# A change to a kernel

A Trainium2 kernel in raw Bass. Each change is traced through the code before it is run; then its result is given, and at the end why.

## The inputs

From the reference program:

~~~python
D_MODEL = 1024
BATCH = 1
SEQ = 256
DEPTH = 1
N_MEM = 256
D_FF = 2816
NORM_EPS = 1e-6
NEG_INF = -1e30
FORCE_SCORE = 1e4
NSA_HEADS = 8
NSA_GROUPS = 2
NSA_HPG = NSA_HEADS // NSA_GROUPS
NSA_HEAD_DIM = 64
CMP_BLOCK = 32
CMP_STRIDE = 16
CMP_HIDDEN = 256
SEL_BLOCK = 64
SEL_TOPK = 16
WINDOW = 512
WIN_QBLOCK = 128
SEL_QCHUNK = 16
REL_BUCKETS = 32
REL_MAX_DIST = 128
DN_HEADS = 4
DN_HEAD_DIM = 128
DN_CONV = 4
DN_CHUNK = 64
X_HEADS = 4
X_HEAD_DIM = 128
N_BRANCH = 3
NSA_Q = NSA_HEADS * NSA_HEAD_DIM
NSA_KV = NSA_GROUPS * NSA_HEAD_DIM
DN_W = DN_HEADS * DN_HEAD_DIM
X_W = X_HEADS * X_HEAD_DIM
IN_SPLITS = (NSA_Q, 6 * NSA_KV, 3 * NSA_HEADS, 3 * DN_W, DN_HEADS, DN_HEADS, DN_W, X_W)
IN_WIDTH = NSA_Q + 6 * NSA_KV + 3 * NSA_HEADS + 3 * DN_W + 2 * DN_HEADS + DN_W + X_W
DEPTH_2 = 2
D_CONV = D_MODEL // 2
D_POOL = D_MODEL // 2
CONV_K = 31
POOL_WINDOWS = (2, 4, 8, 16)
N_POOL_GROUPS = len(POOL_WINDOWS)
POOL_GROUP = D_POOL // N_POOL_GROUPS
N_BRANCHES = 2
def setup_inputs(seed=0):
    out = dict(first_inputs(seed))
    for name, value in second_inputs(seed + 1).items():
        if name != "x":
            out[name + "_2"] = value
    return out
def setup_inputs(seed=0):
    import zlib
    import numpy as np
    out = dict(_drawn_inputs(seed))
    spreads = {}
    factors = {'ffn1_pre_norm': 2.872,
     'ffn1_post_norm': 4.124,
     'cmp_pos_k': 8.0,
     'dn_out_norm': 3.703,
     'mem_norm': 8.0,
     'mix_post_norm': 4.019,
     'ffn2_pre_norm': 4.852,
     'ffn2_post_norm': 6.469,
     'mixer_norm_g_2': 5.493,
     'b_ada_2': 3.068,
     'conv_b_2': 8.0,
     'conv_ln_g_2': 8.0,
     'conv_ln_b_2': 8.0,
     'b_conv_out_2': 8.0,
     'pool_scale_2': 3.626,
     'ffn_norm_g_2': 3.329,
     'b_router_group_2': 8.0,
     'b_router_expert_2': 8.0}
    for name, (base, spread) in spreads.items():
        noise = np.random.default_rng([zlib.crc32(name.encode()), seed]).standard_normal(out[name].shape)
        drawn = base * np.exp(spread * noise) if base else spread * noise
        out[name] = jnp.asarray(drawn.astype(out[name].dtype))
    for name, factor in factors.items():
        out[name] = (out[name] * factor).astype(out[name].dtype)
    return out
~~~

## The kernel

This version passes the check below. Parts that the changes do not touch are left out, as marked.

~~~python
from contextlib import ExitStack
import numpy as np
import concourse.bass as bass
from concourse import mybir
from concourse.alu_op_type import AluOpType as ALU
F32 = mybir.dt.float32
F32R = mybir.dt.float32r
BF16 = mybir.dt.bfloat16
ACT = mybir.ActivationFunctionType
X_AXIS = mybir.AxisListType.X
P = 128
T = 256
# ... lines 13 to 20 left out
AHEAD = 4
ADA_RING = 4
ADA_TILES = 48
NEG = -1e30
HEADS, GROUPS, HPG, DH = 8, 2, 4, 64
CMP_BLOCK, CMP_STRIDE, CMP_HIDDEN = 32, 16, 256
NCMP = T // CMP_STRIDE - 1
NCMP0 = 7
BUCKETS, MAX_DIST = 32, 128
BROW = 384
DNH = 4
LEVELS = 7
LAYERS = 2
EXPERTS, EGROUPS, EPG, EH = 32, 4, 8, 256
PAIRS = EXPERTS // 2
SLOTS = P // 2
CAPACITY = SLOTS
CONV_K = 31
WINDOWS = (2, 4, 8, 16)
IN_W = 3864
def columns(widths):
    out, at = {}, 0
    for name, n in widths:
        out[name] = (at, at + n)
        at += n
    return out, at
CONST_W = [("ident", P), ("upper", P), ("levels", LEVELS * P),
           ("onehot", BROW), ("maskrow", BROW), ("has_block", QT), ("iota4", 4), ("iota8", 8),
           ("inv_count", len(WINDOWS) * 16), ("slots", 64)]
CONST, NCONST = columns(CONST_W)
LAYER_W = [("norm", DC), ("b_ada", 48), ("conv_w", 4 * CONV_K), ("conv_b", 4), ("ln_g", 4), ("ln_b", 4),
           ("b_out", DC), ("pool_scale", DC), ("ffn_norm", DC), ("router", DC * 36), ("router_b", 36)]
PARAM_W = [("ffn1_pre", DC), ("ffn1_post", DC), ("mix_pre", DC), ("mix_post", DC), ("ffn2_pre", DC),
           ("ffn2_post", DC), ("mem_norm", DC), ("final", DC), ("dn_conv", 48), ("dn_norm", 1),
           ("a_log", DNH), ("dt_bias", DNH), ("w_small", DC * 32), ("w2k", 2 * DH), ("w2v", 2 * DH),
           ("posk", 16), ("posv", 16), ("rel", P)]
PARAM_W += [(f"{n}{l}", w) for l in range(LAYERS) for n, w in LAYER_W]
PARAM, NPARAM = columns(PARAM_W)
NFIRST = PARAM["norm0"][0]
def swiglu_order(n):
    out = [("g", 0), ("u", 0)]
    for f in range(1, n):
        out += [("g", f), ("u", f), ("d", f - 1)]
    return out + [("d", n - 1)]
GU_D = [("gu", 0), ("gu", 1), ("gu", 2), ("gu", 3), ("gu", 4), ("d", 0), ("d", 1), ("gu", 5), ("gu", 6), ("d", 2),
        ("gu", 7), ("d", 3)]
def moe_order():
    out = [("gu", 0, k) for k in range(8)]
    for p in range(1, PAIRS):
        out += [(what, p if what == "gu" else p - 1, k) for what, k in GU_D]
    return out + [("d", PAIRS - 1, k) for k in range(4)]
MOE_ORDER = {t: n for n, t in enumerate(moe_order())}
def moe_place(what, p, k):
    return MOE_ORDER[(what, p, k)]
FOURS = PAIRS // 2
MOE_TURN = 48
def moe_events(event):
    def turn(p):
        d, scatter, gather = p >= 1, p >= 2, p // 2 + 1 < FOURS
        event("gu", p, 0)
        if p == 0:
            event("rest", 0, 1)
        event("gu", p, 1)
        if d:
            event("T", p - 1, 0)
        event("gu", p, 2)
        if p == 0:
            event("rest", 0, 2)
        event("gu", p, 3)
        event("V", p, 0)
        if scatter:
            for j in range(3):
                event("S", p - 2, j)
        event("gu", p, 4)
        if d:
            event("d", p - 1, 0)
            event("d", p - 1, 1)
        if gather:
            event("G", p, 0)
        event("gu", p, 5)
# ... lines 101 to 110 stand in the diff
            event("Y", p - 1, 1)
    for c in range(DC):
        event("first", 0, c)
    event("rest", 0, 0)
    for p in range(PAIRS):
        turn(p)
    event("T", PAIRS - 1, 0)
    event("d", PAIRS - 1, 0)
    event("d", PAIRS - 1, 1)
    event("S", PAIRS - 2, 0)
    event("S", PAIRS - 2, 1)
    event("Y", PAIRS - 1, 0)
    event("S", PAIRS - 2, 2)
    event("d", PAIRS - 1, 2)
    event("d", PAIRS - 1, 3)
    event("Y", PAIRS - 1, 1)
    for j in range(3):
        event("S", PAIRS - 1, j)
G_ALL = DC + 2 * (PAIRS - 2)
G_ACT_ALL, G_DVE_ALL = DC // 2 + 2 * (PAIRS - 2), DC // 2
S_PART = ((0, 3), (3, 6), (6, 8))
CHOSEN = (0, 1, 2, 5)
S_LAST = [(PAIRS - 2, DC // 2 - 1)] + [(PAIRS - 1, m) for m in (1, 3, 5)]
def stream():
    out = [("ffn1", w, True) for w in swiglu_order(FC)]
    out += [("memk", m, True) for m in range(4)] + [("memv", m, True) for m in range(4)]
    out += [("dn", m, True) for m in range(8)] + [("z", m, True) for m in range(4)]
    out += [("dv", m, True) for m in range(4)] + [("kv", m, True) for m in range(4)]
    out += [("v", m, True) for m in range(2)] + [("q", m, True) for m in range(4)]
    out += [("memq", m, True) for m in range(4)]
    out += [("w1", m, False) for m in range(8)]
    out += [("gate", m, True) for m in range(24)]
    out += [("branch", (m, b), True) for m in range(4) for b in range(3)]
    out += [("wout", m, True) for m in range(DC)]
    out += [("ffn2", w, True) for w in swiglu_order(FC)]
    for l in range(LAYERS):
        out += [(f"a{l}", m, True) for m in range(8)] + [(f"p{l}", m, True) for m in range(4)]
        out += [(f"G{l}", m, False) for m in range(16)]
        out += [(f"pool{l}", 0, True)] + [(f"conv{l}", m, True) for m in range(4)]
        out += [(f"wout{l}", m, True) for m in range(DC)]
        out += [(f"moe{l}", w, False) for w in moe_order()]
    return out
STREAM = stream()
SPLITS = [r for r, t in enumerate(STREAM) if t[2]]
NUMBER = {r: n for n, r in enumerate(SPLITS)}
START = {}
for _r, _t in enumerate(STREAM):
    START.setdefault(_t[0], _r)
SIDE, RING = RAW + 2, RAW + 2 + 2 * AHEAD
def of_experts(r):
    return STREAM[r][0].startswith("moe")
def last_split(l, j):
    return max(n for n, r in enumerate(SPLITS) if r < START[f"moe{l}"] and n % AHEAD == j)
def ring(l):
    first = START[f"moe{l}"] - 6 * EXPERTS * l
    out = [(first + j) % RAW for j in range(RAW)] + list(range(RAW, SIDE))
    for j in sorted(range(AHEAD), key=lambda j: last_split(l, j)):
        out += [SIDE + j, SIDE + AHEAD + j]
    return out
RINGS = [ring(l) for l in range(LAYERS)]
def slot_of(r):
    if of_experts(r):
        l = int(STREAM[r][0][-1])
        return RINGS[l][(r - START[f"moe{l}"]) % RING]
    return (r - 6 * EXPERTS * sum(r > START[f"moe{l}"] for l in range(LAYERS))) % RAW
SLOT = [slot_of(r) for r in range(len(STREAM))]
USES = [SLOT[:r + 1].count(SLOT[r]) for r in range(len(STREAM))]
BEFORE = [max((q for q in range(r) if SLOT[q] == SLOT[r]), default=None) for r in range(len(STREAM))]
SPLIT_AFTER = {}
for _l in range(LAYERS - 1):
    _end = START[f"moe{_l}"] + 6 * EXPERTS
    for _n in range(AHEAD):
        _n += NUMBER[_end]
        SPLIT_AFTER[_n] = max(r for r in range(_end) if SLOT[r] in (SIDE + _n % AHEAD, SIDE + AHEAD + _n % AHEAD))
LOOPED = {"ffn1": FC, "ffn2": FC}
PEELED = {"ffn1": 2, "ffn2": 1}
FIRST_F = {"ffn1": 0, "ffn2": FC}
TILES_OF = {"ffn1": 3 * FC, "ffn2": 3 * FC}
def moe_tile(l, what, p, k):
    return START[f"moe{l}"] + moe_place(what, p, k)
# ... lines 191 to 332 left out
    def event(what, n, part=None):
        if what == "token":
            TOKEN_BANK[n] = 1 - (last[0] if open_bank[0] is None else open_bank[0])
            last[0] = TOKEN_BANK[n]
        elif what == "out_low":
            transposing[0] = False
        elif what == "stream":
            stage, m, _ = STREAM[n]
            if part[0] == 0:
                if stage == "gate" and transposing[0]:
                    FILL_BANK[n] = 1
                elif stage == "w1":
                    FILL_BANK[n] = m // 4
                elif (stage, m) == ("v", 1):
                    FILL_BANK[n] = FILL_BANK[n - 1]
                else:
                    FILL_BANK[n] = 1 - last[0]
                last[0] = FILL_BANK[n]
            open_bank[0] = FILL_BANK[n] if not part[2] or (stage, m) == ("v", 0) else None
    mixer_events(event)
assign_banks()
def program(nc, wstream, ada_d, c_d, consts_d, params_d, x_d, mem_d, rows_d, out_d):
    with ExitStack() as ctx:
        sems = {}
        def s(name):
            name = SHARED.get(name, (name, 0))[0]
            if name not in sems:
                sems[name] = ctx.enter_context(nc.semaphore(name))
            return sems[name]
# ... lines 362 to 476 left out
        for r, (stage, what, _) in enumerate(STREAM):
            if stage.rstrip("01") in ("memk", "dn", "z", "dv", "q", "kv", "memq", "gate", "a", "p", "G") or (
# ... lines 479 to 482 left out
        def gather_read(eng, l, p):
            eng.wait_ge(s("g_high"), G_ACT_ALL * l + DC // 2 + 2 * p)
            eng.wait_ge(s("g_copy"), G_DVE_ALL * (l + 1))
# ... lines 486 to 599 left out
        def _(pe):
# ... lines 601 to 1110 left out
            for l in range(LAYERS):
# ... lines 1112 to 1122 left out
                for m in range(16):
                    feature_tile(START[f"G{l}"] + m, hhi, hlo, m % 4)
# ... lines 1125 to 1156 left out
                        mm.then_inc(s("ht_mm"), 1)
                hold(1, 16)
                pe.wait_ge(s("mask_ready"), l + 1)
                claim([1], "rank_read", l + 1)
                m0, m1 = rt[:, 384:416], rt[:, 416:448]
                pe.matmul(work[1][:, 0:32], upper, m0, start=True, stop=True)
                pe.matmul(work[1][:, 32:64], ones, m0, start=True, stop=False)
                pe.matmul(work[1][:, 32:64], upper, m1, start=False, stop=True)
                pe.matmul(work[1][:, 64:96], ones, m0, start=True, stop=False)
                pe.matmul(work[1][:, 64:96], ones, m1, start=False, stop=True).then_inc(s("rank_mm"), 1)
                claim(["acc"], "x_ready", 4 * (5 + 2 * l))
                clear([acc[:, b * 512:(b + 1) * 512] for b in range(4)])
                pe.wait_ge(s("flag_ready"), l + 1)
                claim(range(4), "y_low", 2 * PAIRS * (l + 1))
                with pe.If(pe.value_load(overflow[0:1, l:l + 1], min_val=0, max_val=1) > 0):
                    pe.wait_ge(s("norm_rstd"), RSTDS[k + 2])
                    for q in range(QT):
                        mm = pe.matmul(work[1][:, q * P:(q + 1) * P], spread(roots_of[:, 2 + q:3 + q], (P,), (0,)), ident,
                                       start=True, stop=True)
                    mm.then_inc(s(f"spare_up{l}"), 1)
                    with pe.Fori(0, EXPERTS) as u:
                        pe.wait_ge(s(f"spare_weights{l}"), along(3, u, 1))
                        for q in range(QT):
                            pe.matmul(work[1][:, q * P:(q + 1) * P], ones, var[:, q * P:(q + 1) * P],
                                      start=True, stop=True)
                        pe.wait_ge(s(f"spare_loaded{l}"), along(192, u, 192))
                        for bank in (2, 3):
                            for f in range(2):
                                for c in range(DC):
                                    w = gate2[:, 2 * c + bank - 2, f * P:(f + 1) * P]
                                    mm = pe.matmul(work[bank][:, f * T:(f + 1) * T], w, hf[:, c, :],
                                                   start=(c == 0), stop=(c == DC - 1))
                        mm.then_inc(s(f"spare_up{l}"), 1)
                        pe.wait_ge(s(f"spare_act{l}"), along(2, u, 2))
                        for f in range(2):
                            for m in range(DC):
                                mm = pe.matmul(acc_c[:, m, :], spare_d[:, f, m * P:(m + 1) * P], pair_b[:, f, :],
                                               start=False, stop=False, skip_group_check=True)
                        mm.then_inc(s(f"spare_free{l}"), 1)
                pe.wait_ge(s("slots_ready"), 4 * l + 1)
                base = PAIRS * l
                tok_hi = hhi[:, :, :].rearrange("p c t -> p (c t)")
                tok_lo = hlo[:, :, :].rearrange("p c t -> p (c t)")
                def gather(bank, c, sel, at=0):
                    for j, tok in enumerate((tok_hi, tok_lo)):
                        for q in range(QT):
                            mm = pe.matmul(work[bank][:, at:at + T], tok[:, q * D + c * P:q * D + (c + 1) * P],
                                           sel(q), start=(j + q == 0), stop=(j + q == 2), skip_group_check=True)
                    return mm
                def event(what, p, k):
                    if what == "first":
                        if k >= 4:
                            done = s("g_high") if k % 2 == 0 else s("g_copy")
                            pe.wait_ge(done, (G_ACT_ALL, G_DVE_ALL)[k % 2] * l + (k - 4) // 2 + 1)
                        gather(k % 4, k, lambda q: select[:, q, 0:2, :].rearrange("p n t -> p (n t)")
                               ).then_inc(s("g_mm"), 1)
                    elif what == "V":
                        if p == 0:
                            pe.wait_ge(s("g_copy"), G_DVE_ALL * l + DC // 2)
                            pe.wait_ge(s("slots_ready"), 4 * l + 2)
                        else:
                            pe.wait_ge(s("act_turned"), base + p)
                        if p == 1:
                            pe.wait_ge(s("slots_ready"), 4 * (l + 1))
                        for q in range(QT):
                            pe.matmul(work[1][:, q * P:(q + 1) * P], select[:, q, p, :], identr[:],
                                      start=True, stop=True)
                        for q in range(QT):
                            mm = pe.matmul(work[1][:, T:T + 4], select[:, q, p, :], halves[:, q, p, :],
                                           start=(q == 0), stop=(q == QT - 1))
                        mm.then_inc(s("selectT_mm"), 1)
                    elif what == "G":
                        if k == 0:
                            pe.wait_ge(s("selectT_ready"), base + p + 1)
                            pe.wait_ge(s("wslot_read"), 2 * (base + p + 1))
                        else:
                            pe.wait_ge(s("g_high"), G_ACT_ALL * l + DC // 2 + 2 * p + 1)
                        n = 2 * (p // 2 + 1)
                        for j in range(2):
                            mm = gather(1, 4 * (p % 2) + 2 * k + j,
# ... lines 1237 to 1243 stand in the diff
                        r = moe_tile(l, "gu", p, k)
                        w, _ = tile_ready(r)
                        for e in range(2):
                            a = (2 * (p % 2) + e) * SLOTS
                            mm = pe.matmul(work[0][SLOTS * e:SLOTS * e + SLOTS, :], xg[:, p // 2 % 2, k, a:a + SLOTS],
                                           w[:, e * 512:(e + 1) * 512], start=(k == 0), stop=(k == DC - 1),
                                           skip_group_check=True)
                        mm.then_inc(s("pe_tile"), 1)
                    elif what == "T":
                        pe.wait_ge(s("mprod"), base + p + 1)
                        pe.wait_ge(s("act_turned"), base + p)
                        if p < PAIRS - 2:
                            pe.wait_ge(s("g_high"), G_ACT_ALL * l + DC // 2 + 2 * (p + 1))
                        else:
                            pe.wait_ge(s("selectT_ready"), base + p + 1)
                            pe.wait_ge(s("wslot_read"), 2 * (base + p + 1))
                        for f in range(2):
                            mm = pe.transpose(work[1][:, T + f * P:T + (f + 1) * P], pair_b[:, 0, f * P:(f + 1) * P], ident)
                        mm.then_inc(s("turn_mm"), 1)
                    elif what == "d":
                        if k == 0:
                            pe.wait_ge(s("act_turned"), base + p + 1)
                        if p >= 1 and k % 2 == 0:
                            pe.wait_ge(s("y_low"), 2 * (base + p) - 1 + k // 2)
                        r = moe_tile(l, "d", p, k)
                        w, _ = tile_ready(r)
                        half, f = k // 2, k % 2
                        for e in range(2):
                            own = slice(SLOTS * e, SLOTS * e + SLOTS)
                            mm = pe.matmul(work[2 + half][own, :], turned[:, f, own], w[:, e * 512:(e + 1) * 512],
                                           start=(f == 0), stop=(f == 1), skip_group_check=True)
                        mm.then_inc(s("pe_tile"), 1)
                    elif what == "S":
                        if k == 0:
                            pe.wait_ge(s("y_low"), 2 * (base + p) + (1 if p == PAIRS - 1 else 2))
                        sel = selectT[:, p, :]
                        for m in range(*S_PART[k]):
                            if p == PAIRS - 1 and m == DC // 2:
                                pe.wait_ge(s("y_low"), 2 * (base + p) + 2)
                            for y in (yshi, yslo):
                                mm = pe.matmul(acc_c[:, m, :], y[:, m * P:(m + 1) * P], sel, start=False,
                                               stop=False, skip_group_check=True)
                            if (p, m) in S_LAST:
                                mm.then_inc(s("s_last"), 1)
                        if k == 2:
                            mm.then_inc(s("s_mm"), 1)
                moe_events(event)
            norm_sum(7 + 3 * LAYERS)
            norm_row(7 + 3 * LAYERS, 0)
        @block.scalar
        def _(act):
            done = [0, 0]
            def hi(n, i=None, turn=6):
                if n >= len(SPLITS):
                    return
                tile_loaded(act, SPLITS[n], i, turn)
                if n in SPLIT_AFTER:
                    act.wait_ge(s("pe_tile"), SPLIT_AFTER[n] + 1)
                elif n >= AHEAD:
                    act.wait_ge(s("pe_tile"), along(SPLITS[n - AHEAD] + 1, i, turn))
                act.activation(whi[n % AHEAD][:], tiles[SLOT[SPLITS[n]]][:], ACT.Copy).then_inc(s("hi_done"), 1)
            def evac(r, out, bank, func=ACT.Copy):
                act.wait_ge(s("pe_tile"), r + 1)
                src = work[bank][:, 0:T]
                if len(out.shape) == 3:
                    src = src.rearrange("p (q f) -> p q f", q=QT)
                assert EVAC[r] == done[0]
                act.activation(out, src, func).then_inc(s("tile_evac"), 1)
                done[0] += 1
            def square(j, src):
                a = slice(j * 512, (j + 1) * 512)
                act.activation(flat_hf[:, a], src[:, a], ACT.Square).then_inc(s("norm_sq"), 1)
            def squares_x(update):
                for j in range(4):
                    act.wait_ge(s("x_ready"), 4 * (update - 1) + j + 1)
                    square(j, xflat)
            def squares_ffn(n, end):
                for j in range(4):
                    if j < 3:
                        act.wait_ge(s("ffn_out"), 3 * n + j + 1)
# ... lines 1324 to 1593 left out
            for l in range(LAYERS):
# ... lines 1595 to 1615 left out
                for m in range(16):
                    evac(START[f"G{l}"] + m, gate2[:, m, :], m % 4, ACT.Sigmoid)
# ... lines 1618 to 1668 left out
                def event(what, p, k):
                    if what == "first" and k % 2 == 0:
                        act.wait_ge(s("g_mm"), G_ALL * l + k + 1)
                        scaled_shifted(xg[:, 0, k, :], work[k % 4][:, 0:T], k).then_inc(s("g_high"), 1)
                    elif what == "V":
                        act.wait_ge(s("selectT_mm"), base + p + 1)
                        act.activation(selectT[:, p, :], work[1][:, 0:T], ACT.Copy).then_inc(s("selectT_ready"), 1)
                    elif what == "G":
                        act.wait_ge(s("g_mm"), G_ALL * l + DC + 2 * p + k + 1)
                        c = 4 * (p % 2) + 2 * k
                        for j in range(2):
                            ins = scaled_shifted(xg[:, (p // 2 + 1) % 2, c + j, :], work[1][:, j * T:(j + 1) * T], c + j)
                        ins.then_inc(s("g_high"), 1)
                    elif what == "A":
                        act.wait_ge(s("pe_tile"), moe_tile(l, "gu", p, 7) + 1)
                        act.activation(pair_a[:, 0, :], work[0][:, 0:T], ACT.Silu).then_inc(s("msilu"), 1)
                    elif what == "T":
                        act.wait_ge(s("turn_mm"), base + p + 1)
                        act.activation(pair_a[:, 1, :], work[1][:, T:2 * T], ACT.Copy).then_inc(s("act_turned"), 1)
                    elif what == "Y":
                        act.wait_ge(s("pe_tile"), moe_tile(l, "d", p, 2 * k + 1) + 1)
                        if p == 0:
                            act.wait_ge(s("wslot_read"), 2 * (base + 1))
                        elif p == PAIRS - 1 and k == 0:
                            act.wait_ge(s("s_last"), len(S_LAST) * l + 1)
                        else:
                            act.wait_ge(s("s_mm"), base + p)
                        w = rt[:, 576 + p:577 + p]
                        act.activation(yshi[:, k * 512:(k + 1) * 512], work[2 + k][:, :], ACT.Copy,
                                       scale=w).then_inc(s("y_high_moe"), 1)
# ... lines 1699 to 1704 left out
        def _(dve):
# ... lines 1706 to 2169 left out
            for l in range(LAYERS):
# ... lines 2171 to 2252 left out
                evacuated(dve, f"G{l}", 15)
# ... lines 2254 to 2391 left out
                def event(what, p, k):
                    if what == "first" and k % 2 == 1:
                        dve.wait_ge(s("g_mm"), G_ALL * l + k + 1)
                        dve.tensor_scalar(xg[:, 0, k, :], work[k % 4][:, 0:T], gs_col(l, 1, k), mod_col(l, 3, k),
                                          ALU.mult, ALU.add).then_inc(s("g_copy"), 1)
                    elif what == "rest":
                        for q in range(QT):
                            ins = chosen(slice(2 * CHOSEN[k + 1], (2 * CHOSEN[k + 2]) if k < 2 else PAIRS), q)
                        ins.then_inc(s("slots_ready"), 1)
                    elif what == "V":
                        dve.wait_ge(s("selectT_mm"), base + p + 1)
                        dve.wait_ge(s("selectT_ready"), base + p + 1)
                        for j in range(2):
                            rows = slice(64 * j, 64 * j + 64)
                            dve.tensor_reduce(rt[rows, 576 + p:577 + p], spread(work[1][rows, T + j:T + j + 1], (2,), (2,)), X_AXIS, ALU.add
                                              ).then_inc(s("wslot_read"), 1)
                    elif what == "A":
                        dve.wait_ge(s("msilu"), base + p + 1)
                        dve.tensor_tensor(pair_b[:, 0, :], work[0][:, T:2 * T], pair_a[:, 0, :], ALU.mult
                                          ).then_inc(s("mprod"), 1)
                    elif what == "Y":
                        if p == 0:
                            dve.wait_ge(s("wslot_read"), 2 * (base + 1))
                        w = rt[:, 576 + p:577 + p]
                        c = slice(k * 512, (k + 1) * 512)
                        dve.wait_ge(s("y_high_moe"), 2 * (base + p) + k + 1)
                        dve.scalar_tensor_tensor(yslo[:, c], work[2 + k][:, :], w, yshi[:, c].bitcast(F32),
                                                 ALU.mult, ALU.subtract).then_inc(s("y_low"), 1)
# ... lines 2420 to 2491 left out
def host_stream(a):
# ... lines 2493 to 2504 left out
    for r, (stage, m, _) in enumerate(STREAM):
# ... lines 2506 to 2515 left out
        elif name in ("ffn1", "ffn2"):
# ... lines 2517 to 2552 left out
        elif name == "G":
# ... lines 2554 to 2580 left out
~~~

## The check

Each version is built for the chip and then run in the instruction-level simulator with its race detector on. The run must end, and the outputs must be finite and agree with the reference within bounds. A version can fail by a data race, a semaphore race, a deadlock, NaN or inf, wrong values, a read of memory that it has not written, or a refusal by the build. The simulator fills memory that was never written with NaN and refuses most reads of bytes that still belong to an earlier tile.

## Change 1, to the kernel above

~~~diff
--- before.py
+++ after.py
@@ -101,10 +101,12 @@
         event("gu", p, 6)
         if d:
             event("d", p - 1, 2)
-        if gather:
+        if gather and p > 0:
             event("G", p, 1)
         event("gu", p, 7)
         event("A", p, 0)
+        if gather and p == 0:
+            event("G", p, 1)
         if d:
             event("d", p - 1, 3)
             event("Y", p - 1, 0)
@@ -1237,7 +1239,11 @@
                                         lambda q: select[:, q, n:n + 2, :].rearrange("p n t -> p (n t)"), j * T)
                         mm.then_inc(s("g_mm"), 1)
                     elif what == "gu":
-                        if k == 0 and p % 2 == 0:
+                        if p == 0 and k % 2 == 0:
+                            pe.wait_ge(s("g_high"), G_ACT_ALL * l + k // 2 + 1)
+                        elif p == 0:
+                            pe.wait_ge(s("g_copy"), G_DVE_ALL * l + k // 2 + 1)
+                        elif k == 0 and p % 2 == 0:
                             gather_read(pe, l, p)
                         if k == 0:
                             pe.wait_ge(s("mprod"), base + p)
~~~

### Trace

1. Hunk 1, in `moe_events`: `event("G", p, 1)` for p == 0 moves from before `gu(0,7)` to after `A(0)`; other p keep their place. It touches `work[1]`, `xg[:, 1, 2:4, :]`, `g_mm` and `g_high`. Hunk 2, in the PE's `gu`: for p == 0 the single `gather_read` at k == 0 is replaced by a per-k wait on `g_high` (even k) or `g_copy` (odd k). It touches `xg[:, 0, k, :]` and `work[0]`.

2. Hunk 1, PE order for turn 0: gu0, gu1, gu2, gu3, V0, gu4, G(0,0), gu5, gu6, gu7, G(0,1). The ACT order becomes V0, G(0,0), A(0), G(0,1). Does this form a cycle? ACT's A waits `pe_tile` for `gu(0,7)`, which the PE now issues before G(0,1). G(0,1) on the PE waits `g_high` >= 4 + 0 + 1 = 5 (l = 0), which ACT's G(0,0) supplies as its fifth increment, ahead of A. ACT's G(0,1) waits `g_mm` >= 8 + 0 + 1 + 1 = 10, the PE's tenth gather. No wait points forward, so there is no cycle here.

3. Do counts or later readers of the moved G shift? `g_high` still runs firsts 1 to 4, G(0,0) 5, G(0,1) 6. `T(0)` waits 4 + 2*1 = 6 and comes in turn 1, after `gu(1,1)`, so bank 1 is drained before the transpose writes it. The new `xg` slot 1 is first read in turn 2, where `gather_read` asks 4 + 4 = 8, which covers 6. For p = 13, the last turn with G, nothing changes. Bank 1 itself: G(0,0) waits `selectT_ready` and `wslot_read`, and G(0,1) waits for ACT's read of G(0,0). Hunk 1 closes.

4. Hunk 2, the stationary operand, `xg`. `first` k even is written by ACT with one `g_high` each: k = 0, 2, 4, 6 give 1, 2, 3, 4. k//2 + 1 gives the same numbers. Odd k is written by DVE: k = 1, 3, 5, 7 give `g_copy` 1 to 4, and k//2 + 1 gives 1, 2, 3, 4. For l = 1 the bases are G_ACT_ALL = 4 + 28 = 32 and G_DVE_ALL = 4, matching the increments per layer. Each `xg[:, 0, k, :]` read is therefore covered.

5. What else did the removed wait cover? For p = 0, `gather_read` asked `g_high` >= G_ACT_ALL*l + 4 and `g_copy` >= 4(l+1): all eight firsts evacuated. The firsts use `gather(k % 4, k, ...)`, so k = 0 and k = 4 both land in `work[0]`. ACT reads them with `scaled_shifted(xg[:, 0, k, :], work[k % 4][:, 0:T], k)`. `gu` also writes `work[0]`, namely `work[0][SLOTS * e:SLOTS * e + SLOTS, :]`, starting at k == 0 with `start=True`.

6. Does anything order `gu(0,0)` after ACT's read of first 4? That read posts `g_high` = 3. The PE's earlier waits: first 4 asks `g_high` 1, first 6 asks (6-4)//2 + 1 = 2, first 5 and first 7 ask `g_copy` 1 and 2. The new `gu(0,0)` asks `g_high` 0//2 + 1 = 1, weaker than what is already known. Then `mprod` >= base + 0 is the previous layer's total. `tile_ready(r)` is called with the weight tile; its body is left out, and no printed line ties it to `g_high`. The first PE request for 3 is at `gu(0,4)`, four accumulation steps too late.

7. Could in-order queues help? The PE's matmuls complete in order among themselves, but ACT is a separate engine. The Trainium skill's architecture page says a matmul does not block another engine's access unless a semaphore stands between them. The same `work[0]` columns 0:T are written over all 128 partitions by the two e halves, so the overlap is in the same bytes, and the bank and quadrants agree as well.

8. Are other banks exposed likewise? Bank 1 (firsts 1 and 5) is next written by V0, which asks `g_copy` 4(l) + 4, so that one is closed. Banks 2 and 3 hold firsts 2, 6, 3, 7; their next writer is `d(0,0)` in turn 1, after `gu(0,6)` and `gu(0,7)` asked 4 on each semaphore. Only bank 0 is open.

9. Finding: in each layer `gu(0,0)` through `gu(0,3)` may overwrite `work[0]` while ACT still reads first 4 from it. The missing order exists on every schedule, so the race detector should meet it in layer 0. Overwritten values would be a consequence; no wait that never completes was found. The forecast is a data race, a PSUM bank conflict on bank 0.

Verdict before the run: it fails with a data race (chance of passing: 5 in 100).

### Result

The version failed with a data race.

~~~text
PsumBankConflict: PSUM bank conflict (core 0): PE WRITE(work0) and the earlier Activation READ(work0) both use PSUM bank 4, partitions 0-31, and nothing orders them: the earlier instruction is Activation instruction #599 and engine PE is only synchronized with Activation instructions through #598.
Prior Instruction I-12704 : ACT Activation wait:S[g_mm]>=5 out=[dt.float32@xg_set+1024:[[4096, 128], [1, 256]]] in=[dt.float32@work0_set:[[512, 128], [1, 256]], dt.float32@mod_set+28:[[96, 128], [1, 1]], dt.float32@gscale_set+12:[[32, 128], [1, 1]], 0] func=ActivationFunctionType.Identity  update:S[g_high]++1
Current Instruction I-7565 :  PE Matmult wait:S[loaded5]>=704 out=[dt.float32@work0_set:[[512, 64], [1, 512]]] in=[dt.float32@raw5_set:[[1024, 128], [1, 512]], dt.float32@xg_set:[[4096, 128], [1, 64]]] start_tensor_calc=True stop_tensor_calc=False tile_size=(128, 64) tile_position=(0, 0) 
~~~

## Trying a fix

Steps 6 and 9 found this. The bank's writer, instruction I-7565, is `gu(0,0)` on `work0`; its reader, Activation #599 (`g_mm`>=5, `g_high`++), is first 4. PE knows only #598. The wait must ask `g_high` 3; banks 1 to 3 are already covered.

~~~diff
--- before.py
+++ after.py
@@ -1241,5 +1241,5 @@
                     elif what == "gu":
                         if p == 0 and k % 2 == 0:
-                            pe.wait_ge(s("g_high"), G_ACT_ALL * l + k // 2 + 1)
+                            pe.wait_ge(s("g_high"), G_ACT_ALL * l + max(3, k // 2 + 1))
                         elif p == 0:
                             pe.wait_ge(s("g_copy"), G_DVE_ALL * l + k // 2 + 1)
~~~

At k = 0 the wait now counts ACT's reads of firsts 0, 2 and 4, so both uses of `work[0]` are drained before the first `gu` matmul; k = 6 still asks 4. First 4's gather is already issued, so no cycle arises. The per-k waits for `xg` remain. The remaining risk is a fault in the moved `G(0,1)` or in left-out lines that the first conflict hid; the printed waits show none. Chance of passing: 92 in 100.

The patched version passed the check.

The run confirms that asking `g_high` 3 at `gu(0,0)` orders the PE's write after the read of first 4, and that the moved `G(0,1)` passes beside it; no run tested that hunk alone, and the patched version was not run on a chip. The patch cures the fault. It gives up starting `gu(0,0)` before first 4 is evacuated, but `gu(0,0)` still need not wait for firsts 5, 6 and 7.

## Why change 1 failed

The deciding rule is on the Trainium skill's PSUM page: a TensorE write and a ScalarE read on one bank and quadrant must be ordered. Before the change `gather_read`, asking for all eight firsts, protected these lines.

By that page overlapping accesses raise `PSUM_COLLISION` and mostly give the reader wrong data, so a run on a chip can give wrong values. Whether the two accesses overlap on a chip was not tested.

The trace in hindsight. The forecast before the first run was right. Step 6 decided it, counting 1, 2 and then the missing 3 on `g_high`.

Step 2 is false in "the PE's tenth gather": `G` calls `gather` twice per `g_mm` increment, so the tenth increment follows gather calls 11 and 12. The awaited value 10 is right.

Step 8 is false in giving `d(0,0)` as the next writer of both banks 2 and 3: `work[2 + half]` with `half = k // 2` makes `d(0,0)` write `work[2]`, and `work[3]` is first written by `d(0,2)`. That comes later still, so the closure stands.

Step 9's "bank 0" is the index of `work`, as in step 8; the message prints the PSUM bank, 4, where `work[0]` lies.

The result settles what step 6 left open: `tile_ready`, whose body is left out, gives no such order, since the message has PE synchronized with Activation only through #598 at the write. Step 8's closures of banks 1, 2 and 3 agree with the patched version, which passed.

To carry over. When one wait for all evacuations is split into per-piece waits, check the destination bank and quadrants of each write as well as its operand: another engine may still be reading a later piece there, and that read must be ordered before the write.
